# A change to a kernel

A Trainium2 kernel in Tile for eight cores. Each change is traced through the code before it is run; then its result is given, and at the end why.

## The inputs

From the reference program:

~~~python
D_MODEL = 1024
BATCH = 1
SEQ = 2048
DEPTH = 1
N_BRANCH = 4
BRANCH_W = D_MODEL // 2
DN_HEADS = 4
DN_DK = BRANCH_W // DN_HEADS
DN_DV = BRANCH_W // DN_HEADS
DN_CHUNK = 64
CONV_W = 4
GM_GROUPS = 4
GM_CH = BRANCH_W // GM_GROUPS
GM_CHUNK = 128
SW_HEADS = 8
SW_KV_HEADS = 2
SW_HD = BRANCH_W // SW_HEADS
SW_WINDOW = 128
SW_BLOCK = 128
MEM_LEN = 256
XM_HEADS = 4
XM_HD = BRANCH_W // XM_HEADS
EPS = 1e-6
NEG_INF = -1e30
IN_SPLITS = [
    3 * BRANCH_W,
    BRANCH_W,
    DN_HEADS,
    DN_HEADS,
    2 * BRANCH_W,
    BRANCH_W,
    SW_HEADS * SW_HD,
    SW_KV_HEADS * SW_HD,
    SW_KV_HEADS * SW_HD,
    BRANCH_W,
    XM_HEADS * XM_HD,
    BRANCH_W,
    N_BRANCH * D_MODEL,
]
D_IN = sum(IN_SPLITS)
kernel_name = "hybrid_parallel_gated_deltanet_gmlp_swa_memory"
_drawn_inputs = setup_float32
def setup_float32(seed: int = 0) -> dict:
    key = jax.random.key(0)
    ks = jax.random.split(key, 20)
    f32 = jnp.float32
    nrm = lambda k, shape, scale: jax.random.normal(k, shape, f32) * scale
    dt = jnp.exp(jax.random.uniform(ks[8], (DEPTH, DN_HEADS), f32,
                                    math.log(1e-3), math.log(1e-1)))
    return {
        "x": nrm(ks[0], (BATCH, SEQ, D_MODEL), 1.0),
        "mem": nrm(ks[1], (BATCH, MEM_LEN, D_MODEL), 1.0),
        "norm_pre": 1.0 + nrm(ks[2], (DEPTH, D_MODEL), 0.1),
        "norm_post": 1.0 + nrm(ks[3], (DEPTH, D_MODEL), 0.1),
        "norm_mem": 1.0 + nrm(ks[4], (DEPTH, D_MODEL), 0.1),
        "w_in": nrm(ks[5], (DEPTH, D_MODEL, D_IN), D_MODEL ** -0.5),
        "conv_w": nrm(ks[6], (DEPTH, CONV_W, 3 * BRANCH_W), CONV_W ** -0.5),
        "a_log": jnp.log(jax.random.uniform(ks[7], (DEPTH, DN_HEADS), f32, 1.0, 16.0)),
        "dt_bias": dt + jnp.log(-jnp.expm1(-dt)),
        "dn_norm": 1.0 + nrm(ks[9], (DEPTH, DN_DV), 0.1),
        "gm_norm": 1.0 + nrm(ks[10], (DEPTH, BRANCH_W), 0.1),
        "spatial_w": nrm(ks[11], (DEPTH, GM_GROUPS, GM_CHUNK, GM_CHUNK), GM_CHUNK ** -0.5),
        "spatial_b": 1.0 + nrm(ks[12], (DEPTH, GM_GROUPS, GM_CHUNK), 0.1),
        "sinks": nrm(ks[13], (DEPTH, SW_HEADS), 1.0),
        "w_mem_kv": nrm(ks[14], (DEPTH, D_MODEL, 2 * BRANCH_W), D_MODEL ** -0.5),
        "w_up": nrm(ks[15], (DEPTH, N_BRANCH, BRANCH_W, D_MODEL), BRANCH_W ** -0.5),
        "w_out": nrm(ks[16], (DEPTH, D_MODEL, D_MODEL), D_MODEL ** -0.5),
    }
def setup_float32(seed=0):
    import zlib
    import numpy as np
    out = dict(_drawn_inputs(seed))
    spreads = {}
    factors = {'norm_mem': 6.586, 'sinks': 64.0, 'dn_norm': 3.648, 'gm_norm': 8.0, 'spatial_b': 6.146}
    for name, (base, spread) in spreads.items():
        noise = np.random.default_rng([zlib.crc32(name.encode()), seed]).standard_normal(out[name].shape)
        drawn = base * np.exp(spread * noise) if base else spread * noise
        out[name] = __import__('jax').numpy.asarray(drawn.astype(out[name].dtype))
    for name, factor in factors.items():
        out[name] = (out[name] * factor).astype(out[name].dtype)
    return out
def setup_inputs():
    return {k: jnp.asarray(v).astype(jnp.bfloat16) for k, v in setup_float32(0).items()}
~~~

## The kernel

This version passes the check below. Parts that the changes do not touch are left out, as marked.

~~~python
from contextlib import ExitStack
import ml_dtypes
import numpy as np
import concourse.bass as bass
from concourse import mybir
from concourse.kernels.custom_comms.operand import get_peer_info
from concourse.libnrt import PhysicalAddress, logical_to_physical_core_id
F32 = mybir.dt.float32
BF = mybir.dt.bfloat16
U8 = mybir.dt.uint8
ALU = mybir.AluOpType
ACT = mybir.ActivationFunctionType
AX = mybir.AxisListType
EPS = 1e-6
NEG = -1e30
RG = [list(range(8))]
G0 = 5896
def input_shard_spec():
    return {"w_mem_kv": (None, None, ("core_a", "core_b", "hbm"))}
def _constants():
    p = np.arange(128)
    bf = ml_dtypes.bfloat16
# ... lines 23 to 45 left out
def kernel(tc, ins, outs):
    nc = tc.nc
    out = outs[0]
    V, S, G, T, SY = nc.vector, nc.scalar, nc.gpsimd, nc.tensor, nc.sync
# ... lines 50 to 58 left out
    PS = bass.MemoryType.PSUM
    es = ExitStack()
    with es:
        es.enter_context(tc.manual_schedule())
        cst = es.enter_context(tc.tile_pool(name="cst", bufs=1))
        wp = es.enter_context(tc.tile_pool(name="wp", bufs=5))
        act = es.enter_context(tc.tile_pool(name="act", bufs=1))
        tmp = es.enter_context(tc.tile_pool(name="tmp", bufs=2))
        pp = es.enter_context(tc.tile_pool(name="pp", bufs=1, space=PS))
        def mmb(name, shape=(128, 512), dt=F32):
            return pp.tile(list(shape), dt, name=name, tag="mm", bufs=3)
        def dnb(name, shape=(128, 512), dt=F32):
            return pp.tile(list(shape), dt, name=name, tag="dn", bufs=3)
        def axb(name, shape=(128, 512), dt=F32):
            return pp.tile(list(shape), dt, name=name, tag="ax", bufs=2)
        def t2k(name, shape, dt=BF):
            return tmp.tile(list(shape), dt, name=name, tag="t2k", bufs=4)
        warm = cst.tile([128, 512], BF, name="warm")
        V.memset(warm[:], 0.0)
        cb = cst.tile([128, 640], BF, name="cb")
        S.dma_start(out=cb[:], in_=cb_d[:, :])
        rows = cst.tile([65, 128], BF, name="rows")
        S.dma_start(out=rows[48:56, :], in_=ins["norm_pre"][0].rearrange("(k p) -> k p", p=128))
        S.preload_act_table_set("natural_log_exp_and_others")
        S.dma_start(out=rows[0:48, :], in_=ins["conv_w"][0].rearrange("j (t p) -> (j t) p", p=128))
        S.dma_start(out=rows[56:64, :], in_=ins["norm_mem"][0].rearrange("(k p) -> k p", p=128))
        S.dma_start(out=rows[64:65, :], in_=ins["dn_norm"][0:1, :])
# ... lines 86 to 88 left out
        att = es.enter_context(tc.tile_pool(name="att", bufs=1))
        early = ers.enter_context(tc.tile_pool(name="early", bufs=1))
        xt = early.tile([128, 3, 1024], BF, name="xt")
        def slab(c0, n=512):
            w = wp.tile([128, 8, n], BF, name="wslab", tag="w")
            SY.dma_start(out=w[:], in_=w_in[:, :, c0:c0 + n])
            return w
# ... lines 96 to 99 left out
        flag = cst.tile([128, 1], F32, name="flag")
        SY.dma_start(out=flag[:], in_=flag_d[bass.ds(pid * 128, 128), :])
        dtb = cst.tile([128, 4], BF, name="dtb")
        G.dma_start(out=dtb[:], in_=ins["dt_bias"][0:1, :].to_broadcast([128, 4]))
        alog = cst.tile([128, 4], BF, name="alog")
        G.dma_start(out=alog[:], in_=ins["a_log"][0:1, :].to_broadcast([128, 4]))
        e0 = cst.tile([128, 128], BF, name="e0")
        G.memset(e0[:], 0.0)
        G.memset(e0[0:1, :], 1.0)
        onesb = cst.tile([128, 128], BF, name="onesb")
        G.memset(onesb[:], 1.0 / 128.0)
        one1 = cst.tile([128, 1], BF, name="one1")
        G.memset(one1[:], 1.0)
        bsr = cst.tile([128, 512], BF, name="bsr")
        G.memset(bsr[:], 0.0)
        kz = att.tile([128, 2, 2, 384], BF, name="kz")
        G.memset(kz[:], 0.0)
        pidv = V.partition_id()
        second, third, done = [], [], set()
        pend, late = [], []
        def flush(everything=False):
            work = late[:] + pend[:]
            late.clear()
            pend.clear()
            for f in work:
                f()
            if everything and (late or pend):
                flush(True)
        cnt = {'b': 0, 's': 0, 'r': 0}
        def bulk():
            cnt['b'] += 1
            flush()
            return next(fill, None) is not None
        def step():
            cnt['s'] += 1 if second or third else 0
            if second and next(second[0], None) is None:
                second.clear()
            elif not second and third and next(third[0], None) is None:
                third.clear()
        def run(chain, odd=1):
            for r, n in enumerate(chain):
                step()
                for _ in range((odd if r % 2 else 1) if n is None else n):
                    bulk()
        wps = dnb("wps")
        for _ in range(11):
            T.matmul(wps[:], lhsT=warm[:, 0:128], rhs=warm[:], start=True, stop=True)
        ss = act.tile([128, 3], F32, name="ss")
        rr = act.tile([128, 3], F32, name="rr")
        hT = act.tile([128, 8, 384], BF, name="hT")
        pv = cst.tile([128, 65], F32, name="pv")
        convf = pv[:, 0:48].rearrange("p (j t) -> p j t", j=4)
        gpf, gmf, dnn = pv[:, 48:56], pv[:, 56:64], pv[:, 64:65]
        def xsum(t, dve=False):
            junk = t2k("junk", (128, 1024))
            if dve:
                V.scalar_tensor_tensor(out=junk[:], in0=xt[:, t, :], scalar=1.0, in1=xt[:, t, :], op0=ALU.mult, op1=ALU.mult, accum_out=ss[:, t:t + 1])
            else:
                S.activation(out=junk[:], in_=xt[:, t, :], func=ACT.Square, accum_out=ss[:, t:t + 1])
        def xrms(t):
            S.activation(out=rr[:, t:t + 1], in_=ss[:, t:t + 1], func=ACT.Ln, scale=1.0 / 1024, bias=EPS)
            S.activation(out=rr[:, t:t + 1], in_=rr[:, t:t + 1], func=ACT.Exp, scale=-0.5)
            if t == 0:
                V.tensor_mul(rr[:, 0:1], rr[:, 0:1], flag[:])
        def dummy(n):
            for _ in range(n):
                T.matmul(wps[:], lhsT=warm[:, 0:128], rhs=warm[:], start=True, stop=True)
        def xscale(t):
            V.tensor_scalar_mul(xt[:, t, :], xt[:, t, :], rr[:, t:t + 1])
# ... lines 169 to 198 left out
        def small(name, shape=(128, 2, 4)):
            return act.tile(list(shape), F32, name=name)
# ... lines 201 to 207 left out
        S.activation(out=nea[:], in_=alog[:], func=ACT.Exp)
        V.tensor_scalar_max(beta[:], bap[:, :, 0:4], -80.0)
        S.activation(out=beta[:], in_=beta[:], func=ACT.Exp, scale=-1.0)
        V.tensor_tensor(yv[:], bap[:, :, 4:8], dtb[:].unsqueeze(1).to_broadcast([128, 2, 4]), ALU.add)
        V.scalar_tensor_tensor(out=ay[:], in0=yv[:], scalar=-1.0, in1=yv[:], op0=ALU.mult, op1=ALU.max)
        S.activation(out=ay[:], in_=ay[:], func=ACT.Exp, scale=-1.0)
        S.activation(out=ay[:], in_=ay[:], func=ACT.Ln, bias=1.0)
        V.tensor_scalar_add(beta[:], beta[:], 1.0)
        V.reciprocal(beta[:], beta[:])
        V.scalar_tensor_tensor(out=sp[:], in0=yv[:], scalar=0.0, in1=ay[:], op0=ALU.max, op1=ALU.add)
        V.scalar_tensor_tensor(out=gg[:], in0=sp[:], scalar=-1.0, in1=nea[:].unsqueeze(1).to_broadcast([128, 2, 4]), op0=ALU.mult, op1=ALU.mult)
        xrms(0)
        S.preload_act_table_set("gelu_apprx_tanh_and_others")
        zs = {}
        def proj(w, i, evac, box, off=0):
            j = i % 2
            if j == 0:
                box[0] = mmb("psz", (128, 2, 256))
            ps = box[0]
            for k in range(8):
                T.matmul(ps[:, j, :], lhsT=w[:, k, off + i * 128:off + (i + 1) * 128], rhs=hT[:, k, 128:384], start=(k == 0), stop=(k == 7))
            if j == 1:
                pend.append(lambda: evac(i - 1, ps))
        def proj4(c0, evac, w=None, off=0):
            box = [None]
            if w is None:
                w = slab(c0)
            for i in range(4):
                proj(w, i, evac, box, off)
                yield 1
        def gmuv():
            yield from proj4(2056, lambda i, ps: S.activation(out=gu[:, i:i + 2, :], in_=ps[:], func=ACT.Gelu_apprx_tanh), wgu, 8)
            w = slab(2056 + 512)
            for t in range(2):
                ps = mmb("psgv")
                def evac(t=t, ps=ps):
                    S.activation(out=vn[:, t, :], in_=ps[:], func=ACT.Gelu_apprx_tanh)
                    junk = t2k("junk", (128, 512))
                    V.scalar_tensor_tensor(out=junk[:], in0=vn[:, t, :], scalar=1.0, in1=vn[:, t, :], op0=ALU.mult, op1=ALU.mult, accum_out=vs[:, t:t + 1])
# ... lines 247 to 252 left out
        vn = att.tile([128, 2, 512], BF, name="vn")
        gu = att.tile([128, 4, 256], BF, name="gu")
        vs = act.tile([128, 2], F32, name="vs")
# ... lines 256 to 264 left out
        dn = dns.enter_context(tc.tile_pool(name="dn", bufs=1))
        ghi = act.tile([128, 8], BF, name="ghi")
        glo = act.tile([128, 8], BF, name="glo")
# ... lines 268 to 270 left out
        gbc = dn.tile([128, 2, 8, 128], BF, name="gbc")
        for i, gx in enumerate((ghi, glo)):
            G.tensor_copy(gbc[:, i], gx[:].unsqueeze(2).to_broadcast([128, 8, 128]))
        Tm = dn.tile([128, 2, 4, 128], BF, name="Tm")
        TT = dn.tile([128, 2, 4, 128], BF, name="TT")
        for m in (Tm, TT):
            G.tensor_copy(m[:].rearrange("p t h c -> p (t h) c"), ident.unsqueeze(1).to_broadcast([128, 8, 128]))
        def zproj2(nm, c0):
            z = act.tile([128, 4, 256], BF, name="z" + nm)
            zs[nm] = z
            def evac(i, ps):
                th = t2k("th", (128, 2, 256))
                S.activation(out=th[:], in_=ps[:], func=ACT.Tanh, scale=0.5)
                late.append(lambda: V.scalar_tensor_tensor(out=z[:, i:i + 2, :], in0=th[:], scalar=1.0, in1=ps[:], op0=ALU.add, op1=ALU.mult))
            yield from proj4(c0, evac)
        mall = act.tile([128, 8, 256], BF, name="mall")
        qkv = dn.tile([128, 12, 256], BF, name="qkv")
        def taps(cacc, ps, ti):
            V.tensor_scalar_mul(cacc, ps[:, 0:256], convf[:, 0, ti:ti + 1])
            for j in range(1, 4):
                V.scalar_tensor_tensor(out=cacc, in0=ps[:, j:j + 256], scalar=convf[:, j, ti:ti + 1], in1=cacc, op0=ALU.mult, op1=ALU.add)
        def convmm(w, i, ps):
            for k in range(8):
                T.matmul(ps[:], lhsT=w[:, k, i * 128:(i + 1) * 128], rhs=hT[:, k, 125:384], start=(k == 0), stop=(k == 7))
        def conv(base):
            w = slab(base * 128)
            for i in range(4):
                ti = base + i
                ps = mmb("cps", (128, 259))
                convmm(w, i, ps)
                def evac(ps=ps, ti=ti):
                    cacc = t2k("cacc", (128, 256), F32)
                    taps(cacc[:], ps, ti)
                    th = t2k("th", (128, 256))
                    S.activation(out=th[:], in_=cacc[:], func=ACT.Tanh)
                    late.append(lambda: V.scalar_tensor_tensor(out=qkv[:, ti, :], in0=th[:], scalar=1.0, in1=cacc[:], op0=ALU.add, op1=ALU.mult))
                pend.append(evac)
                yield 1
        kacc = dn.tile([128, 4, 256], F32, name="kacc")
        kth = att.tile([128, 4, 256], BF, name="kth", tag="Pm", bufs=2)
        memt = att.tile([128, 2, 1024], BF, name="memt", tag="lg")
        wk = slab(512)
        for i in range(4):
            ps = dnb("kps", (128, 259))
            convmm(wk, i, ps)
            taps(kacc[:, i, :], ps, 4 + i)
            if i % 2:
                S.activation(out=kth[:, i - 1:i + 1, :], in_=kacc[:, i - 1:i + 1, :], func=ACT.Tanh)
            bulk()
            if i % 2:
                V.scalar_tensor_tensor(out=qkv[:, 3 + i:5 + i, :], in0=kth[:, i - 1:i + 1, :], scalar=1.0, in1=kacc[:, i - 1:i + 1, :], op0=ALU.add, op1=ALU.mult)
        flush(True)
        ksq = t2k("ksq", (128, 4, 256))
        V.tensor_mul(ksq[:], qkv[:, 4:8, :], qkv[:, 4:8, :])
        blk = cst.tile([128, 2, 7, 64], U8, name="blk")
        G.dma_start(out=blk[:].rearrange("p a b c -> p (a b c)"), in_=blk_d[:, :])
        G.dma_start(out=memt[:], in_=mem.rearrange("(t p) d -> p t d", p=128))
        qsw = att.tile([128, 4, 256], BF, name="qsw")
        qxm = att.tile([128, 4, 256], BF, name="qxm")
        vd = att.tile([128, 3, 2, 2, 64], BF, name="vd")
        ms2 = act.tile([128, 2], F32, name="ms2")
        gt = act.tile([128, 8, 4, 256], BF, name="gt")
        mT = act.tile([128, 8, 256], BF, name="mT")
        gmn = cst.tile([128, 512], BF, name="gmn")
        wsn = cst.tile([128, 4, 128], BF, name="wsn")
        sw0 = cst.tile([128, 256], BF, name="sw0")
        sinks = cst.tile([128, 8], BF, name="sinks")
        sinkf = act.tile([128, 8], F32, name="sinkf")
        gpost = cst.tile([128, 1024], BF, name="gpost")
        def memkv():
            memT = att.tile([128, 8, 256], BF, name="memT", tag="PTm")
            for t in range(2):
                junk = t2k("junk", (128, 1024))
                S.activation(out=junk[:], in_=memt[:, t, :], func=ACT.Square, accum_out=ms2[:, t:t + 1])
            S.activation(out=ms2[:], in_=ms2[:], func=ACT.Ln, scale=1.0 / 1024, bias=EPS)
            S.activation(out=ms2[:], in_=ms2[:], func=ACT.Exp, scale=-0.5)
            S.activation(out=vs[:], in_=vs[:], func=ACT.Ln, scale=1.0 / 512, bias=EPS)
            S.activation(out=vs[:], in_=vs[:], func=ACT.Exp, scale=-0.5)
            for t in range(2):
                V.tensor_scalar_mul(memt[:, t, :], memt[:, t, :], ms2[:, t:t + 1])
            yield 1
            yield 1
            wm = wp.tile([128, 8, 128], BF, name="wm", tag="w")
            SY.dma_start(out=wm[:], in_=ins["w_mem_kv"][0].rearrange("(k p) n -> p k n", p=128))
            yield 1
            yield 1
            for t in range(2):
                tp = axb("tpm", (128, 8, 128), BF)
                for k in range(8):
                    T.transpose(tp[:, k, :], memt[:, t, k * 128:(k + 1) * 128], ident)
                V.tensor_tensor(memT[:, :, t * 128:(t + 1) * 128], tp[:], gmf.unsqueeze(2).to_broadcast([128, 8, 128]), ALU.mult)
                yield 1
            yield 1
            mps = axb("mps", (128, 256))
            for k in range(8):
                T.matmul(mps[:], lhsT=wm[:, k, :], rhs=memT[:, k, :], start=(k == 0), stop=(k == 7))
            mkv = act.tile([128, 256], BF, name="mkv")
            S.copy(mkv[:], mps[:])
            with tc.collective(replica_groups=RG, shared_outs=[mall[:]], sems=1) as cc:
                (recv,) = cc.sems
                inc = cc.remote_dma_broadcast_einops(mall[:], mkv[:], remote_sem=recv, repeat="R p f -> S p R f")
                cc.wait_inc(recv, inc, acquire=[mall[:]])
            yield 1
        def swkv():
            w = slab(4104, 256)
            ps = mmb("psk", (128, 384))
            for k in range(8):
                T.matmul(ps[:], lhsT=w[:, k, 0:128], rhs=hT[:, k, :], start=(k == 0), stop=(k == 7))
            def ek():
                for kv in range(2):
                    for par in range(2):
                        S.copy(kz[par * 64:par * 64 + 64, kv, par, :], ps[kv * 64:kv * 64 + 64, :])
            pend.append(ek)
            yield 1
            ps2 = mmb("psv", (128, 3, 128))
            for t in range(3):
                for k in range(8):
                    T.matmul(ps2[:, t, :], lhsT=hT[:, k, t * 128:(t + 1) * 128], rhs=w[:, k, 128:256], start=(k == 0), stop=(k == 7))
            def ev():
                for r_ in range(2):
                    S.copy(vd[:, :, :, r_, :], ps2[:].rearrange("p t (v c) -> p t v c", v=2))
            pend.append(ev)
            yield 1
        def gmlp():
# ... lines 395 to 397 left out
            wsT = att.tile([128, 4, 128], BF, name="wsT")
# ... lines 399 to 413 left out
        def gate(n):
            for hf in range(2):
                yield from proj4(G0 + n * 1024 + hf * 512, lambda i, ps: S.activation(out=gt[:, hf * 4 + i:hf * 4 + i + 2, n, :], in_=ps[:], func=ACT.Tanh, scale=0.5))
        def swa():
            V.tensor_copy(sinkf[:], sinks[:])
            PTc = att.tile([128, 2, 2, 4, 2, 128], BF, name="PTc")
            for t in range(2):
                msk = sw0[:] if t == 0 else cb[:, 384:640]
                for i2 in range(2):
                    lg = att.tile([128, 4, 256], F32, name="lg", tag="lg")
                    mx = tmp.tile([128, 4], F32, name="mx")
                    sm_ = tmp.tile([128, 4], F32, name="sm_")
                    es_ = tmp.tile([128, 4], F32, name="es_")
                    sk = sinkf[:, i2 * 4:i2 * 4 + 4]
                    for i in range(2):
                        ps = axb("pss", (128, 2, 256))
                        for par in range(2):
                            T.matmul(ps[:, par, :], lhsT=qsw[:, i2 * 2 + i, t * 128:(t + 1) * 128], rhs=kz[:, i2, par, t * 128:t * 128 + 256], start=True, stop=True)
                        for par in range(2):
                            h = i * 2 + par
                            V.tensor_tensor_reduce(out=lg[:, h, :], in0=ps[:, par, :], in1=msk, scale=1.0, scalar=sk[:, h:h + 1], op0=ALU.add, op1=ALU.max, accum_out=mx[:, h:h + 1])
                        if i == 0:
                            yield 1
                    V.tensor_sub(es_[:], sk, mx[:])
                    V.tensor_scalar_mul(mx[:], mx[:], -1.0)
                    yield 1
                    Pm = att.tile([128, 4, 256], BF, name="Pm", tag="Pm", bufs=2)
                    for h in range(4):
                        S.activation(out=Pm[:, h, :], in_=lg[:, h, :], func=ACT.Exp, bias=mx[:, h:h + 1], accum_out=sm_[:, h:h + 1])
                    S.activation(out=es_[:], in_=es_[:], func=ACT.Exp)
                    yield 1
                    V.tensor_add(sm_[:], sm_[:], es_[:])
                    V.reciprocal(sm_[:], sm_[:])
                    for h in range(4):
                        V.tensor_scalar_mul(Pm[:, h, :], Pm[:, h, :], sm_[:, h:h + 1])
                    yield 1
                    tp = axb("tps", (128, 2, 2, 2, 128), BF)
                    for b in range(2):
                        for i in range(2):
                            for par in range(2):
                                T.transpose(tp[:, b, i, par, :], Pm[:, i * 2 + par, b * 128:(b + 1) * 128], ident)
                    S.copy(PTc[:, t, :, i2 * 2:i2 * 2 + 2, :, :].rearrange("p b i r q -> p b (i r q)"), tp[:].rearrange("p b i r q -> p b (i r q)"))
                    yield 1
            while "c" not in done:
                yield 1
            for i in range(4):
                ps = axb("pso", (128, 2, 2, 128))
                for t in range(2):
                    for b in range(2):
                        T.matmul(ps[:, t].rearrange("p r q -> p (r q)"), lhsT=vd[:, t + b, i // 2].rearrange("p r c -> p (r c)"), rhs=PTc[:, t, b, i].rearrange("p r q -> p (r q)"), start=(b == 0), stop=(b == 1))
                for par in range(2):
                    pr = slice(par * 64, par * 64 + 64)
                    z = zs["c"][pr, i, :].rearrange("p (t q) -> p t q", t=2)
                    V.scalar_tensor_tensor(out=z, in0=ps[pr, :, par, :], scalar=0.5, in1=z, op0=ALU.mult, op1=ALU.mult)
                yield 1
        def xm():
            mv = att.tile([128, 2, 512], BF, name="mv")
# ... lines 471 to 476 left out
            PTm = att.tile([128, 2, 4, 256], BF, name="PTm", tag="PTm")
            xsc = 128.0 ** -0.5
            for t in range(2):
                Pm = att.tile([128, 4, 256], BF, name="Pmm", tag="Pm", bufs=2)
                mx = tmp.tile([128, 4], F32, name="mxm")
                sm_ = tmp.tile([128, 4], F32, name="smm")
# ... lines 483 to 515 left out
        def load_up(n):
            wu = wp.tile([128, 4, 1024], BF, name="wup", tag="w")
            SY.dma_start(out=wu[:], in_=ins["w_up"][0, n].rearrange("(c p) d -> p c d", p=128))
            wup[n] = wu
        yb = {1: "b", 2: "c", 3: "m", 0: "a"}
        def up(n, t=None):
            if n not in wup:
                load_up(n)
            step_d, ts_ = (2, slice(0, 256)) if t is None else (4, slice(t * 128, (t + 1) * 128))
            for d in range(0, 8, step_d):
                ps = mmb("psu", (128, step_d, 512 // step_d))
                for j in range(step_d):
                    for c in range(4):
                        T.matmul(ps[:, j, :], lhsT=wup[n][:, c, (d + j) * 128:(d + j + 1) * 128], rhs=zs[yb[n]][:, c, ts_], start=(c == 0), stop=(c == 3))
                def evac(ps=ps, d=d):
                    m, g = mT[:, d:d + step_d, ts_], gt[:, d:d + step_d, n, ts_]
                    if n == 1:
                        V.scalar_tensor_tensor(out=m, in0=g, scalar=1.0, in1=ps[:], op0=ALU.add, op1=ALU.mult)
                    else:
                        pr = t2k("pr", (128, step_d, 512 // step_d))
                        V.scalar_tensor_tensor(out=pr[:], in0=g, scalar=1.0, in1=ps[:], op0=ALU.add, op1=ALU.mult)
                        V.tensor_add(m, m, pr[:])
                pend.append(evac)
                yield 1
        def both(a, b, na=1, nb=1):
            live = True
            while live:
                live = False
                for g, m in ((a, na), (b, nb)):
                    for _ in range(m):
                        v = next(g, None)
                        if v is not None:
                            live = True
                            yield v
        def bulk_stream():
            G.dma_start(out=gmn[:], in_=ins["gm_norm"][0:1, :].to_broadcast([128, 512]))
            G.dma_start(out=wsn[:], in_=ins["spatial_w"][0].rearrange("g p q -> p g q"))
            G.dma_start(out=bsr[0:1, :], in_=ins["spatial_b"][0:1].rearrange("o g p -> o (g p)"))
            SY.dma_start(out=sw0[:], in_=sw0_d[bass.ds(pid * 128, 128), :])
            G.dma_start(out=sinks[:], in_=ins["sinks"][0:1, :].to_broadcast([128, 8]))
            G.dma_start(out=gpost[:], in_=ins["norm_post"][0:1, :].to_broadcast([128, 1024]))
            yield from proj4(3592, lambda i, ps: S.mul(qsw[:, i:i + 2, :], ps[:], 0.125))
            yield from swkv()
            flush(True)
            second.append(memkv())
            yield from proj4(4872, lambda i, ps: S.copy(qxm[:, i:i + 2, :], ps[:]))
            flush(True)
            S.preload_act_table_set("exp_and_others")
            third.append(attn())
            yield from both(conv(8), gate(1), 1, 2)
            flush(True)
            done.add("v")
            yield from zproj2("b", 3080)
            flush(True)
            done.add("b")
            yield from both(conv(0), gate(2), 1, 2)
            flush(True)
            done.add("q")
            yield from zproj2("c", 4360)
            flush(True)
            done.add("c")
            yield from zproj2("m", 5384)
            flush(True)
            done.add("m")
            yield from gate(3)
            yield from zproj2("a", 1536)
            yield from gate(0)
            print('MS up2',cnt,bool(second),bool(third))
            while second or third:
                step()
            print('MS up2 go',cnt)
            yield from up(1)
            yield from up(2)
            yield from up(3, 0)
        def attn():
            sw = swa()
            for _ in range(6):
                yield next(sw)
            def rest():
                while "b" not in done:
                    yield 1
                yield from gmlp()
                yield from xm()
            yield from both(sw, rest())
        fill = bulk_stream()
        qs = act.tile([128, 4, 256], BF, name="qs")
        aT = act.tile([128, 2, 4, 128], BF, name="aT")
        uw = act.tile([128, 2, 4, 256], BF, name="uw")
        Qt = act.tile([128, 2, 4, 128], BF, name="Qt")
        A0, A0T, A1T, B0 = (act.tile([128, 4, 128], BF, name=n) for n in ("A0", "A0T", "A1T", "B0"))
        xch = act.tile([128, 2, 4, 128], BF, name="xch")
        lk, ff, rk, irk, eg = small("lk"), small("ff"), small("rk"), small("irk"), small("eg")
        bc, nb, dl, kdl = small("bc"), small("nb"), small("dl"), small("kdl")
        def chain():
# ... lines 610 to 616 left out
            S.activation(out=lk[:], in_=sm[:, 0:8].rearrange("p (t h) -> p t h", t=2), func=ACT.Ln, bias=EPS)
            S.activation(out=rk[:], in_=lk[:], func=ACT.Exp, scale=-0.5)
            S.activation(out=irk[:], in_=lk[:], func=ACT.Exp, scale=0.5)
            gcv = sm[:, 8:16].rearrange("p (t h) -> p t h", t=2)
            S.activation(out=eg[:], in_=gcv, func=ACT.Exp)
            V.scalar_tensor_tensor(out=ff[:], in0=lk[:], scalar=0.5, in1=gcv, op0=ALU.mult, op1=ALU.add)
            V.tensor_mul(bc[:], beta[:], rk[:])
            V.tensor_scalar_mul(nb[:], bc[:], -1.0)
            yield None
            EB = dn.tile([128, 2, 4, 128], BF, name="EB")
            DD = dn.tile([128, 2, 4, 128], BF, name="DD")
            for t in range(2):
# ... lines 629 to 632 left out
                V.tensor_sub(kdl[:, t, :], gB[:, :, 127], ff[:, t, :])
                Dx = t2k("Dx", (128, 4, 128), F32)
                for h in range(4):
                    V.scalar_tensor_tensor(out=Dx[:, h, :], in0=gB[:, h, :], scalar=ff[:, t, h:h + 1], in1=decay, op0=ALU.subtract, op1=ALU.add)
                S.activation(out=EB[:, t], in_=gB[:], func=ACT.Exp)
                S.activation(out=dl[:, t, :], in_=gB[:, :, 127], func=ACT.Exp)
                yield None
                S.activation(out=DD[:, t], in_=Dx[:], func=ACT.Exp)
            S.activation(out=kdl[:], in_=kdl[:], func=ACT.Exp)
            Nn = dn.tile([128, 2, 4, 128], BF, name="Nn")
            for t in range(2):
                ts_ = slice(t * 128, (t + 1) * 128)
                kk = dnb("kk", (128, 4, 128))
                for h in range(4):
                    T.matmul(kk[:, h, :], lhsT=qkv[:, 4 + h, ts_], rhs=qkv[:, 4 + h, ts_], start=True, stop=True)
                for h in range(4):
                    V.scalar_tensor_tensor(out=Nn[:, t, h, :], in0=kk[:, h, :], scalar=nb[:, t, h:h + 1], in1=DD[:, t, h, :], op0=ALU.mult, op1=ALU.mult)
                yield None
            kd = dn.tile([128, 2, 4, 128], BF, name="kd")
            vk = dn.tile([128, 2, 4, 2, 128], BF, name="vk")
            def side():
                bcst = lambda a, t: a[:, t, :].unsqueeze(2).to_broadcast([128, 4, 128])
                for t in range(2):
                    kt = axb("kt", (128, 4, 128), BF)
                    for h in range(4):
                        T.transpose(kt[:, h, :], qkv[:, 4 + h, t * 128:(t + 1) * 128], ident)
                    V.tensor_tensor(vk[:, t, :, 1, :], kt[:], bcst(eg, t), ALU.mult)
                    V.tensor_tensor(kd[:, t], kt[:], bcst(kdl, t), ALU.mult)
                    yield 1
                while "v" not in done:
                    yield 1
                for t in range(2):
                    kt = axb("vt", (128, 4, 128), BF)
                    for h in range(4):
                        T.transpose(kt[:, h, :], qkv[:, 8 + h, t * 128:(t + 1) * 128], ident)
                    V.tensor_tensor(vk[:, t, :, 0, :], kt[:], bcst(irk, t), ALU.mult)
                    yield 1
                while "q" not in done:
                    yield 1
                for t in range(2):
                    ts_ = slice(t * 128, (t + 1) * 128)
                    kq = axb("kq", (128, 4, 128))
                    for h in range(4):
                        T.matmul(kq[:, h, :], lhsT=qkv[:, 4 + h, ts_], rhs=qkv[:, h, ts_], start=True, stop=True)
                    V.tensor_mul(aT[:, t], kq[:], DD[:, t])
                    yield 1
                S.activation(out=qs[:], in_=qkv[:, 0:4, :], func=ACT.Square, scale=0.128)
                G.tensor_mul(EB[:].rearrange("p t h c -> p h t c"), EB[:].rearrange("p t h c -> p h t c"), qkv[:, 0:4, :].rearrange("p h (t c) -> p h t c", t=2))
                yield 1
            sd = side()
            def half(ap, b, which):
                return ap.rearrange("p h (n two b) -> p h n two b", two=2, b=b)[:, :, :, which, :]
            def predicate(dst, src, b, lv, which):
                m = blk[:, which, lv, :].rearrange("p (n b) -> p n b", b=b)
                V.copy_predicated(half(dst, b, which), m.unsqueeze(1).to_broadcast([128, 4, 64 // b, b]), src)
            Yt = {}
            for lv in range(7):
                b = 1 << lv
                for t in range(2):
# ... lines 692 to 697 left out
                    else:
                        Yt[t] = dn.tile([128, 4, 128], BF, name="Y", bufs=2)
# ... lines 700 to 705 left out
                for t in range(2):
                    Y = Yt[t]
                    Z = dnb("Z", (128, 2, 4, 64))
# ... lines 709 to 714 left out
                    predicate(TT[:, t], Z[:, 1].rearrange("p h (n b) -> p h n b", b=b), b, lv, 1)
                    yield None
            while next(sd, None) is not None:
                yield None
            for t in range(2):
                for hp in range(2):
                    up_ = dnb("up_", (128, 2, 256))
                    for j in range(2):
                        h = hp * 2 + j
                        T.matmul(up_[:, j, :], lhsT=TT[:, t, h, :], rhs=vk[:, t, h].rearrange("p a c -> p (a c)"), start=True, stop=True)
                    V.tensor_tensor(uw[:, t, hp * 2:hp * 2 + 2, :], up_[:], bc[:, t, hp * 2:hp * 2 + 2].unsqueeze(2).to_broadcast([128, 2, 256]), ALU.mult)
                yield None
            for hp in range(2):
                m0 = dnb("m0", (128, 2, 256))
                for j in range(2):
                    h = hp * 2 + j
                    T.matmul(m0[:, j, :], lhsT=kd[:, 0, h, :], rhs=uw[:, 0, h, :], start=True, stop=True)
                S.copy(B0[:, hp * 2:hp * 2 + 2, :], m0[:, :, 0:128])
                for j in range(2):
                    h = hp * 2 + j
                    V.scalar_tensor_tensor(out=A0[:, h, :], in0=ident, scalar=dl[:, 0, h:h + 1], in1=m0[:, j, 128:256], op0=ALU.mult, op1=ALU.subtract)
            m1 = dnb("m1", (128, 4, 128))
# ... lines 737 to 750 left out
            for t in range(2):
                aw = dnb("aw", (128, 4, 128))
                for h in range(4):
                    T.matmul(aw[:, h, :], lhsT=uw[:, t, h, 128:256], rhs=aT[:, t, h, :], start=True, stop=True)
                V.tensor_sub(Qt[:, t], EB[:, t], aw[:])
            m1 = dnb("m1", (128, 4, 128))
            for h in range(4):
                T.matmul(m1[:, h, :], lhsT=uw[:, 0, h, 128:256], rhs=kd[:, 0, h, :], start=True, stop=True)
            for h in range(4):
                V.scalar_tensor_tensor(out=A0T[:, h, :], in0=ident, scalar=dl[:, 0, h:h + 1], in1=m1[:, h, :], op0=ALU.mult, op1=ALU.subtract)
        for _ in range(4):
            bulk()
        run(chain(), 2)
        print('MS',0,cnt,bool(second),bool(third))
        dns.close()
        exs = ExitStack()
        ex = exs.enter_context(tc.tile_pool(name="ex", bufs=1))
        xall = ex.tile([128, 8, 1024], BF, name="xall")
# ... lines 769 to 772 left out
        Sall = ex.tile([128, 8, 512], BF, name="Sall")
        G.memset(Sall[:, 0, :], 0.0)
        for _ in range(8):
            step()
            bulk()
        Sin = act.tile([128, 2, 512], BF, name="Sin")
# ... lines 779 to 800 left out
        wo = []
        for hf in range(2):
            wo_ = wp.tile([128, 4, 1024], BF, name="wo", tag="w")
            SY.dma_start(out=wo_[:], in_=ins["w_out"][0].rearrange("(k p) d -> p k d", p=128)[:, hf * 4:hf * 4 + 4, :])
            wo.append(wo_)
        xr = act.tile([128, 2, 1024], BF, name="xr")
# ... lines 807 to 843 left out
        fin = es.enter_context(tc.tile_pool(name="fin", bufs=1))
        every = fin.tile([128, 2, 8, 1024], BF, name="every")
        res = act.tile([128, 2, 1024], BF, name="res")
        ov = out[0].rearrange("(r t p) d -> t p r d", t=2, p=128)
        groups = ((1, 2), (4, 5), (3, 6), (7,))
        cc = es.enter_context(tc.collective(replica_groups=RG, shared_outs=[every[:]], sems=8))
        rms = {}
        def out_mm(t):
            po = [(axb if t == 0 else mmb)("pof") for _ in range(2)]
            fs = act.tile([128, 2], F32, name="fs", bufs=2)
            junk = t2k("junk", (128, 1024))
            for hf in range(2):
                for k in range(8):
                    T.matmul(po[hf][:], lhsT=mT[:, k, t * 128:(t + 1) * 128], rhs=wo[k // 4][:, k % 4, hf * 512:(hf + 1) * 512], start=(k == 0), stop=(k == 7))
                S.activation(out=junk[:, hf * 512:hf * 512 + 512], in_=po[hf][:], func=ACT.Square, accum_out=fs[:, hf:hf + 1])
            rms[t] = po, fs
        def out_norm(t):
            po, fs = rms[t]
            V.tensor_scalar(fs[:, 0:1], fs[:, 0:1], 0.25 / 1024, EPS, op0=ALU.mult, op1=ALU.add)
            S.activation(out=fs[:, 1:2], in_=fs[:, 1:2], func=ACT.Ln, scale=0.25 / 1024, bias=fs[:, 0:1])
            S.activation(out=fs[:, 1:2], in_=fs[:, 1:2], func=ACT.Exp, scale=-0.5, bias=float(np.log(0.5)))
            ro = t2k("ro", (128, 1024))
            S.activation(out=ro[:, 512:1024], in_=po[1][:], func=ACT.Copy, scale=fs[:, 1:2])
            V.scalar_tensor_tensor(out=ro[:, 0:512], in0=po[0][:], scalar=fs[:, 1:2], in1=gpost[:, 0:512], op0=ALU.mult, op1=ALU.mult)
            V.tensor_mul(ro[:, 512:1024], ro[:, 512:1024], gpost[:, 512:1024])
            V.tensor_add(res[:, t, :], ro[:], xr[:, t, :])
        def deliver(t):
            for arm in tc.SwitchCoreId([mybir.EngineType.Pool, mybir.EngineType.SP]):
                rank, node = arm.logical % 8, arm.pa.node_id
                first = arm.logical - rank
                root = PhysicalAddress.from_phys(logical_to_physical_core_id(first, node), node_id=node)
                if rank:
                    to = get_peer_info(arm.pa, root)
                    cc.remote_dma(every[:, t, rank, :], res[:, t, :], remote_sem=cc.sems[t * 4 + [rank in g for g in groups].index(True)], pid=to.peer_pid, routing_id=to.peer_routing_id, dma_engine_mask=to.peer_dma_mask)
                else:
                    if t == 0:
                        cc.wait_entry_barrier(synchronizes=[every[:]])
                    SY.dma_start(out=ov[t][:, 0, :], in_=res[:, t, :])
                    for i, g in enumerate(groups):
                        total = 0
                        for r in g:
                            peer = PhysicalAddress.from_phys(logical_to_physical_core_id(first + r, node), node_id=node)
                            total += bin(get_peer_info(peer, arm.pa).peer_dma_mask).count("1")
                        cc.wait_inc(cc.sems[t * 4 + i], total, acquire=[every[:, t, r, :] for r in g])
                        st = g[-1] - g[0] if len(g) > 1 else 1
                        sl = slice(g[0], g[-1] + 1, st)
                        SY.dma_start(out=ov[t][:, sl, :], in_=every[:, t, sl, :])
# ... lines 891 to 907 left out
~~~

## The check

Each version is built for the chip and then run in the instruction-level simulator with its race detector on. The run must end, and the outputs must be finite and agree with the reference within bounds. A version can fail by a data race, a semaphore race, a deadlock, NaN or inf, wrong values, a read of memory that it has not written, or a refusal by the build. The simulator fills memory that was never written with NaN and refuses most reads of bytes that still belong to an earlier tile. Tile gives a tile its slot at its first write; tiles of one tag take their slots in the order in which the code first writes them, while other ready work may be reordered; a deadlock over slots is found when the kernel is built.

## Change 1, to the kernel above

~~~diff
--- before.py
+++ after.py
@@ -61,7 +61,7 @@
     with es:
         es.enter_context(tc.manual_schedule())
         cst = es.enter_context(tc.tile_pool(name="cst", bufs=1))
-        wp = es.enter_context(tc.tile_pool(name="wp", bufs=5))
+        wp = es.enter_context(tc.tile_pool(name="wp", bufs=6))
         act = es.enter_context(tc.tile_pool(name="act", bufs=1))
         tmp = es.enter_context(tc.tile_pool(name="tmp", bufs=2))
         pp = es.enter_context(tc.tile_pool(name="pp", bufs=1, space=PS))
@@ -72,7 +72,7 @@
         def axb(name, shape=(128, 512), dt=F32):
             return pp.tile(list(shape), dt, name=name, tag="ax", bufs=2)
         def t2k(name, shape, dt=BF):
-            return tmp.tile(list(shape), dt, name=name, tag="t2k", bufs=4)
+            return tmp.tile(list(shape), dt, name=name, tag="t2k", bufs=5)
         warm = cst.tile([128, 512], BF, name="warm")
         V.memset(warm[:], 0.0)
         cb = cst.tile([128, 640], BF, name="cb")
@@ -132,14 +132,13 @@
             return next(fill, None) is not None
         def step():
             cnt['s'] += 1 if second or third else 0
-            if second and next(second[0], None) is None:
-                second.clear()
-            elif not second and third and next(third[0], None) is None:
-                third.clear()
-        def run(chain, odd=1):
+            for g in (second, third):
+                if g and next(g[0], None) is None:
+                    g.clear()
+        def run(chain, pace=(1,)):
             for r, n in enumerate(chain):
                 step()
-                for _ in range((odd if r % 2 else 1) if n is None else n):
+                for _ in range(pace[r % len(pace)] if n is None else n):
                     bulk()
         wps = dnb("wps")
         for _ in range(11):
@@ -286,9 +285,10 @@
         mall = act.tile([128, 8, 256], BF, name="mall")
         qkv = dn.tile([128, 12, 256], BF, name="qkv")
         def taps(cacc, ps, ti):
-            V.tensor_scalar_mul(cacc, ps[:, 0:256], convf[:, 0, ti:ti + 1])
             for j in range(1, 4):
                 V.scalar_tensor_tensor(out=cacc, in0=ps[:, j:j + 256], scalar=convf[:, j, ti:ti + 1], in1=cacc, op0=ALU.mult, op1=ALU.add)
+        def tap0(cacc, ps, ti):
+            S.activation(out=cacc, in_=ps[:, 0:256], func=ACT.Copy, scale=convf[:, 0, ti:ti + 1])
         def convmm(w, i, ps):
             for k in range(8):
                 T.matmul(ps[:], lhsT=w[:, k, i * 128:(i + 1) * 128], rhs=hT[:, k, 125:384], start=(k == 0), stop=(k == 7))
@@ -300,19 +300,22 @@
                 convmm(w, i, ps)
                 def evac(ps=ps, ti=ti):
                     cacc = t2k("cacc", (128, 256), F32)
-                    taps(cacc[:], ps, ti)
-                    th = t2k("th", (128, 256))
-                    S.activation(out=th[:], in_=cacc[:], func=ACT.Tanh)
-                    late.append(lambda: V.scalar_tensor_tensor(out=qkv[:, ti, :], in0=th[:], scalar=1.0, in1=cacc[:], op0=ALU.add, op1=ALU.mult))
-                pend.append(evac)
-                yield 1
-        kacc = dn.tile([128, 4, 256], F32, name="kacc")
+                    tap0(cacc[:], ps, ti)
+                    def rest():
+                        taps(cacc[:], ps, ti)
+                        th = t2k("th", (128, 256))
+                        S.activation(out=th[:], in_=cacc[:], func=ACT.Tanh)
+                        late.append(lambda: V.scalar_tensor_tensor(out=qkv[:, ti, :], in0=th[:], scalar=1.0, in1=cacc[:], op0=ALU.add, op1=ALU.mult))
+                    pend.append(rest)
+                evac()
+                yield 1
+        kacc = dn.tile([128, 4, 256], F32, name="kacc", tag="kacc")
         kth = att.tile([128, 4, 256], BF, name="kth", tag="Pm", bufs=2)
-        memt = att.tile([128, 2, 1024], BF, name="memt", tag="lg")
         wk = slab(512)
         for i in range(4):
             ps = dnb("kps", (128, 259))
             convmm(wk, i, ps)
+            tap0(kacc[:, i, :], ps, 4 + i)
             taps(kacc[:, i, :], ps, 4 + i)
             if i % 2:
                 S.activation(out=kth[:, i - 1:i + 1, :], in_=kacc[:, i - 1:i + 1, :], func=ACT.Tanh)
@@ -324,6 +327,7 @@
         V.tensor_mul(ksq[:], qkv[:, 4:8, :], qkv[:, 4:8, :])
         blk = cst.tile([128, 2, 7, 64], U8, name="blk")
         G.dma_start(out=blk[:].rearrange("p a b c -> p (a b c)"), in_=blk_d[:, :])
+        memt = dn.tile([128, 2, 1024], BF, name="memt", tag="kacc")
         G.dma_start(out=memt[:], in_=mem.rearrange("(t p) d -> p t d", p=128))
         qsw = att.tile([128, 4, 256], BF, name="qsw")
         qxm = att.tile([128, 4, 256], BF, name="qxm")
@@ -346,6 +350,7 @@
             S.activation(out=ms2[:], in_=ms2[:], func=ACT.Exp, scale=-0.5)
             S.activation(out=vs[:], in_=vs[:], func=ACT.Ln, scale=1.0 / 512, bias=EPS)
             S.activation(out=vs[:], in_=vs[:], func=ACT.Exp, scale=-0.5)
+            done.add("ln")
             for t in range(2):
                 V.tensor_scalar_mul(memt[:, t, :], memt[:, t, :], ms2[:, t:t + 1])
             yield 1
@@ -557,9 +562,11 @@
             yield from proj4(3592, lambda i, ps: S.mul(qsw[:, i:i + 2, :], ps[:], 0.125))
             yield from swkv()
             flush(True)
+            yield from proj4(4872, lambda i, ps: S.copy(qxm[:, i:i + 2, :], ps[:]))
             second.append(memkv())
-            yield from proj4(4872, lambda i, ps: S.copy(qxm[:, i:i + 2, :], ps[:]))
             flush(True)
+            while "ln" not in done:
+                yield 1
             S.preload_act_table_set("exp_and_others")
             third.append(attn())
             yield from both(conv(8), gate(1), 1, 2)
@@ -583,14 +590,13 @@
             print('MS up2',cnt,bool(second),bool(third))
             while second or third:
                 step()
+                yield 0
             print('MS up2 go',cnt)
             yield from up(1)
             yield from up(2)
             yield from up(3, 0)
         def attn():
             sw = swa()
-            for _ in range(6):
-                yield next(sw)
             def rest():
                 while "b" not in done:
                     yield 1
@@ -622,7 +628,7 @@
             V.scalar_tensor_tensor(out=ff[:], in0=lk[:], scalar=0.5, in1=gcv, op0=ALU.mult, op1=ALU.add)
             V.tensor_mul(bc[:], beta[:], rk[:])
             V.tensor_scalar_mul(nb[:], bc[:], -1.0)
-            yield None
+            yield 2
             EB = dn.tile([128, 2, 4, 128], BF, name="EB")
             DD = dn.tile([128, 2, 4, 128], BF, name="DD")
             for t in range(2):
@@ -636,7 +642,7 @@
                     V.scalar_tensor_tensor(out=Dx[:, h, :], in0=gB[:, h, :], scalar=ff[:, t, h:h + 1], in1=decay, op0=ALU.subtract, op1=ALU.add)
                 S.activation(out=EB[:, t], in_=gB[:], func=ACT.Exp)
                 S.activation(out=dl[:, t, :], in_=gB[:, :, 127], func=ACT.Exp)
-                yield None
+                yield 2
                 S.activation(out=DD[:, t], in_=Dx[:], func=ACT.Exp)
             S.activation(out=kdl[:], in_=kdl[:], func=ACT.Exp)
             Nn = dn.tile([128, 2, 4, 128], BF, name="Nn")
@@ -647,7 +653,7 @@
                     T.matmul(kk[:, h, :], lhsT=qkv[:, 4 + h, ts_], rhs=qkv[:, 4 + h, ts_], start=True, stop=True)
                 for h in range(4):
                     V.scalar_tensor_tensor(out=Nn[:, t, h, :], in0=kk[:, h, :], scalar=nb[:, t, h:h + 1], in1=DD[:, t, h, :], op0=ALU.mult, op1=ALU.mult)
-                yield None
+                yield 2
             kd = dn.tile([128, 2, 4, 128], BF, name="kd")
             vk = dn.tile([128, 2, 4, 2, 128], BF, name="vk")
             def side():
@@ -722,7 +728,8 @@
                     for j in range(2):
                         h = hp * 2 + j
                         T.matmul(up_[:, j, :], lhsT=TT[:, t, h, :], rhs=vk[:, t, h].rearrange("p a c -> p (a c)"), start=True, stop=True)
-                    V.tensor_tensor(uw[:, t, hp * 2:hp * 2 + 2, :], up_[:], bc[:, t, hp * 2:hp * 2 + 2].unsqueeze(2).to_broadcast([128, 2, 256]), ALU.mult)
+                    for j in range(2):
+                        S.activation(out=uw[:, t, hp * 2 + j, :], in_=up_[:, j, :], func=ACT.Copy, scale=bc[:, t, hp * 2 + j:hp * 2 + j + 1])
                 yield None
             for hp in range(2):
                 m0 = dnb("m0", (128, 2, 256))
@@ -758,9 +765,9 @@
                 T.matmul(m1[:, h, :], lhsT=uw[:, 0, h, 128:256], rhs=kd[:, 0, h, :], start=True, stop=True)
             for h in range(4):
                 V.scalar_tensor_tensor(out=A0T[:, h, :], in0=ident, scalar=dl[:, 0, h:h + 1], in1=m1[:, h, :], op0=ALU.mult, op1=ALU.subtract)
-        for _ in range(4):
+        for _ in range(5):
             bulk()
-        run(chain(), 2)
+        run(chain(), (1, 2, 1, 1))
         print('MS',0,cnt,bool(second),bool(third))
         dns.close()
         exs = ExitStack()
@@ -852,9 +859,11 @@
             po = [(axb if t == 0 else mmb)("pof") for _ in range(2)]
             fs = act.tile([128, 2], F32, name="fs", bufs=2)
             junk = t2k("junk", (128, 1024))
+            for kh in range(2):
+                for hf in range(2):
+                    for k in range(kh * 4, kh * 4 + 4):
+                        T.matmul(po[hf][:], lhsT=mT[:, k, t * 128:(t + 1) * 128], rhs=wo[k // 4][:, k % 4, hf * 512:(hf + 1) * 512], start=(k == 0), stop=(k == 7))
             for hf in range(2):
-                for k in range(8):
-                    T.matmul(po[hf][:], lhsT=mT[:, k, t * 128:(t + 1) * 128], rhs=wo[k // 4][:, k % 4, hf * 512:(hf + 1) * 512], start=(k == 0), stop=(k == 7))
                 S.activation(out=junk[:, hf * 512:hf * 512 + 512], in_=po[hf][:], func=ACT.Square, accum_out=fs[:, hf:hf + 1])
             rms[t] = po, fs
         def out_norm(t):
@@ -864,9 +873,14 @@
             S.activation(out=fs[:, 1:2], in_=fs[:, 1:2], func=ACT.Exp, scale=-0.5, bias=float(np.log(0.5)))
             ro = t2k("ro", (128, 1024))
             S.activation(out=ro[:, 512:1024], in_=po[1][:], func=ACT.Copy, scale=fs[:, 1:2])
-            V.scalar_tensor_tensor(out=ro[:, 0:512], in0=po[0][:], scalar=fs[:, 1:2], in1=gpost[:, 0:512], op0=ALU.mult, op1=ALU.mult)
-            V.tensor_mul(ro[:, 512:1024], ro[:, 512:1024], gpost[:, 512:1024])
-            V.tensor_add(res[:, t, :], ro[:], xr[:, t, :])
+            if t == 0:
+                S.activation(out=ro[:, 0:512], in_=po[0][:], func=ACT.Copy, scale=fs[:, 1:2])
+                G.tensor_mul(ro[:], ro[:], gpost[:])
+                G.tensor_add(res[:, t, :], ro[:], xr[:, t, :])
+            else:
+                V.scalar_tensor_tensor(out=ro[:, 0:512], in0=po[0][:], scalar=fs[:, 1:2], in1=gpost[:, 0:512], op0=ALU.mult, op1=ALU.mult)
+                V.tensor_mul(ro[:, 512:1024], ro[:, 512:1024], gpost[:, 512:1024])
+                V.tensor_add(res[:, t, :], ro[:], xr[:, t, :])
         def deliver(t):
             for arm in tc.SwitchCoreId([mybir.EngineType.Pool, mybir.EngineType.SP]):
                 rank, node = arm.logical % 8, arm.pa.node_id
~~~

### Trace

1. The diff in order.
- `wp` goes from 5 to 6 slots and `t2k` from 4 to 5.
- `step` advances both `second` and `third`; `run` takes a tuple of paces.
- `taps` loses tap 0, which `tap0` does on ScalarE. `conv` runs `evac()` at once and pends `rest`.
- `kacc` gets a tag in `dn`, and `memt` moves from `att` tag "lg" to `dn` tag "kacc".
- `memkv` adds "ln" to `done`. `bulk_stream` projects `qxm` before appending `memkv`, then spins on "ln".
- The `up2` drain yields 0. `attn` loses its six lead steps.
- Three `yield None` become `yield 2`.
- `uw` is evacuated by two ScalarE copies per bank.
- There are 5 lead bulks instead of 4.
- `out_mm` is reordered by k halves. `out_norm(0)` uses ScalarE and GpSimd.

2. Space. The widest `w` tile appears to be `wgu`, used at offset 8 (520 columns, 8320 B), so six slots take 49920 B. `t2k` takes 5 × 2048 = 10240 B.
- Printed `cst` tiles sum to about 10048 B.
- `act` is about 67000 B: `gt` 16384, `z` 8192, `hT` 6144, eight 4 KiB entries counting A0..B0 together, the rest small or 2 KiB.
- `att` is 36352 B, with `PTc` 8192 the largest.
- `tmp` is about 10560 B.
- These give about 173900 B. On top sits either `fin` (32768 B) or `dn`: gbc 4096, Tm and TT 4096, qkv 6144, kacc 4096, EB, DD, Nn and kd 8192, vk 4096, Y 2048, again 32768 B.
- The printed total is near 206650 B. The Trainium skill's SBUF page gives about 208 KiB usable, 212992 B.
- Some 6 KiB remains for unprinted tiles. The total cannot be closed, but nothing printed exceeds the limit.

3. `tap0`: `S.activation(out=cacc, in_=ps[:, 0:256], func=ACT.Copy, scale=convf[:, 0, ti:ti + 1])`. The scale is a [128,1] fp32 SBUF operand, the input fp32 PSUM, the output fp32 SBUF. The Trainium skill's ScalarE page allows a per-partition pointer scale. `taps` then accumulates j = 1..3 onto `cacc`. In the K loop `tap0(kacc[:, i, :], ...)` stands directly before `taps(kacc[:, i, :], ...)`. In `conv`, `evac()` issues tap 0 and `rest` follows at the next flush. Both printed callers of `taps` seed the buffer first. ScalarE and VectorE share the bank, but they share the tiles too, so dependency tracking orders them.

4. Do closures in `conv` mix iterations? `rest` closes over locals of one `evac` call (`cacc`, `ps`, `ti`), and `ps` and `ti` are bound as defaults. The nested `late` lambda likewise sees its own `th`. Each is per call, so indices 8..11 and 0..3 land correctly.

5. Could `memt` overwrite a live `kacc`? Both are 4096 B in a one-slot tag. The last `kacc` reader is the i=3 product into `qkv[:, 6:8, :]`, emitted before `flush(True)` and before `memt`'s DMA. The slot release precedes that first write, with no cycle. `memt`'s last reads are the `memkv` transposes. `dns.close()` comes after the whole chain; step 6 places those transposes early.

6. Schedule, assuming no unprinted yield ahead of the first `yield 2`.
- Bulks 1–4 emit `qsw`; bulk 5 emits the K part of `swkv`.
- First `yield 2`: bulk 6 emits the V part; bulk 7 flushes and emits `qxm` unit 1.
- Dx t=0: bulks 8 and 9 emit units 2 and 3. Dx t=1: bulk 10 emits unit 4; bulk 11 appends `memkv`, flushes and spins.
- kk t=0: the next `step` runs `memkv` part 1, which sets "ln"; bulk 12 preloads the table and emits conv(8) unit 1.
- `memkv` then needs `step` 3 for `wm`, 5 and 6 for the transposes, 8 for `mps` and the collective. The seven-level loop alone yields many more times than that.

7. Can the "ln" spin hang the Python build? Each `yield 1` returns to `bulk`, and `run` calls `step` on every trip. `second` is appended before the spin. The five lead bulks never reach it. It ends after one step.

8. Does `t2k` admit a slot cycle? A tile held over a yield is Dx, read by `DD` after two bulks. By step 6, Dx t=0 and t=1 meet only `qxm` units, which take no `t2k`. If an unseen yield shifted the first `memkv` part into that window, two `junk`, one `cacc` and one `th` would follow Dx: four tiles, and five slots hold Dx plus four. A `cacc` lives from its bulk to the second flush after it. In `both(conv(8), gate(1), 1, 2)` the next `cacc` comes three bulks later. In the later `conv(0)` the pattern is the same. No cycle appears.

9. Does interleaving `memkv` with `attn` break shared tags? Within one `step` a `tpm` or `mps` is allocated, written and evacuated, and `pss`/`tps` likewise; `ax` has two slots and no such tile is held across a yield. `swa` now owns "lg", as `memt` left it. `memT` and `PTm` share a slot: `PTm` is written in `xm`, which follows "b" and `gmlp`. "b" needs 12 + 4 bulks plus a final resume after "ln", at most two per visible trip, so about step 9 at the earliest. `memkv` ends its work at step 8, and `gmlp` still lies between. `mall` is therefore written before `xm` reads it.

10. `wm` in tag `w`: between its DMA (step 3) and `mps` (step 8) at most about ten bulks pass, allocating conv(8), two gate slabs and perhaps none further. Six slots hold these without blocking on `wm`. The DMA queue order also stays consistent with earlier readers.

11. Early `swa` inputs: `qsw`, `kz` and `vd` evacuations are flushed before `third.append(attn())`; `sw0` and `sinks` DMAs are issued at the stream start. `zs["c"]` is guarded by `while "c" not in done`. `Pm` has two slots for two sequential consumers; each frees its tile before its next. The unprinted `xm` lines are not guessed at.

12. `yield 0` in the drain: `bulk` tests `is not None`, so 0 counts as live. `second` and `third` are not the generator being executed, so no re-entry arises. Some callers in the `scan` region are left out; a consumer looping on the return value still drains.

13. `uw`: `up_[:, j, :]` is [128,256], the output slice `uw[:, t, hp*2+j, :]` is [128,256], the scale `bc[:, t, h:h+1]` is [128,1] fp32. The same factor multiplies the same head as before.

14. `out_mm`: kh=0 runs k=0..3 for both halves, kh=1 runs k=4..7. `po[0]` and `po[1]` are separate 2 KiB tiles. Two open groups in one bank would clear each other's written bits per the Trainium skill's PSUM page, but each group has its own bank. `start` and `stop` fall at k=0 and k=7.

15. `out_norm(0)`: ScalarE evacuates both PSUM halves, so GpSimd sees only `ro`, `gpost`, `xr`, `res`, all SBUF. The Trainium skill's GPSIMD page warns of reads across cores; these elementwise reads stay on the same partitions. `res` is then read by `deliver(0)` as a tracked operand.

16. Weighing. The riskiest new access is `memt` in the `kacc` slot beside the reordered `memkv`, closed by the last `qkv` product preceding its DMA and by `memkv` finishing well before `dns.close()`. The residual doubt is the SBUF total and unprinted loop code. The forecast is a pass.

Verdict before the run: it passes the check (chance of passing: 77 in 100).

### Result

The version passed the check.

## Why change 1 passed

A near version deadlocked:

~~~text
concourse.bass_interp.DeadlockException: Deadlock detected!
Tile psz_736 (needed by I-737, InstMatmult from kernel.py::227) is waiting for a slot of tag 'mm' of pool 'pp' (bufs=3); all of that tag's slots are held by cps_657, cps_714, psz_670.
Tile wslab_1078 (needed by I-1079, InstDMACopy from kernel.py::94) is waiting for a slot of tag 'w' of pool 'wp' (bufs=6); all of that tag's slots are held by wm_732, wslab_1048, wslab_655, wslab_668, wslab_809, wslab_952.
Tile lg_690 (needed by I-697, InstCustomDveAnt from kernel.py::439) is waiting for a slot of tag 'lg' (without tag= or offset=, a tile's tag is its name) of pool 'att' (bufs=1); all of that tag's slots are held by memt_330.
[cut]
~~~

From that version to this one:

~~~diff
--- before.py
+++ after.py
@@ -307,10 +307,9 @@
                         S.activation(out=th[:], in_=cacc[:], func=ACT.Tanh)
                         late.append(lambda: V.scalar_tensor_tensor(out=qkv[:, ti, :], in0=th[:], scalar=1.0, in1=cacc[:], op0=ALU.add, op1=ALU.mult))
-                    late.append(rest)
-                pend.append(evac)
-                yield 1
-        kacc = dn.tile([128, 4, 256], F32, name="kacc")
+                    pend.append(rest)
+                evac()
+                yield 1
+        kacc = dn.tile([128, 4, 256], F32, name="kacc", tag="kacc")
         kth = att.tile([128, 4, 256], BF, name="kth", tag="Pm", bufs=2)
-        memt = att.tile([128, 2, 1024], BF, name="memt", tag="lg")
         wk = slab(512)
         for i in range(4):
@@ -329,4 +328,5 @@
         blk = cst.tile([128, 2, 7, 64], U8, name="blk")
         G.dma_start(out=blk[:].rearrange("p a b c -> p (a b c)"), in_=blk_d[:, :])
+        memt = dn.tile([128, 2, 1024], BF, name="memt", tag="kacc")
         G.dma_start(out=memt[:], in_=mem.rearrange("(t p) d -> p t d", p=128))
         qsw = att.tile([128, 4, 256], BF, name="qsw")
~~~

The weak spot is `for g in (second, third):`. It advances `memkv` and `swa` in alternation, where the earlier `elif not second and third` kept `swa` back until `memkv` had finished.

`swa` writes `lg`, a one-slot tag. It may do so before `memkv` has transposed `memt`, because those transposes come four yields after `done.add("ln")`. The line that keeps this right is `memt = dn.tile([128, 2, 1024], BF, name="memt", tag="kacc")`.

The near version still had `memt` under tag "lg". Its message names that pair: lg_690 waits for a slot held by memt_330. `memt` stays held until its transposes, which are emitted after wm_732, past I-697. `tc.manual_schedule()` keeps every engine's instructions in the written order, so the later `memT` products of `memkv` and the conv taps likely queue behind I-697 on VectorE, while the transposes likely stand behind I-737 on TensorE. The full mm and w tags in the message are then likely consequences.

In the passing version `memt` waits only for `kacc`, whose last reader, the product into `qkv[:, 6:8, :]`, stands earlier in the code. The rule comes from the check's text: a slot is given at the first write, and one-slot tiles follow code order.

The `late.append(rest)` edit in the same diff is likely not decisive; no run separates the two edits (not run).

On a chip. No chip run of this version is shown, and a pass in the simulator leaves that open.

The trace in hindsight. The forecast was right. Steps 5 and 9 decided it: 5 shows the `kacc` slot has an earlier last reader, and 9 notes "`swa` now owns "lg"". The trace did not follow what two live owners of "lg" would do, which the near run shows. Two statements are false. The first is in step 2: "eight 4 KiB entries counting A0..B0 together". The printed `act` tiles give six: `mall`, `mT`, `uw`, `xr`, `res` and the four 1 KiB tiles together. With five 2 KiB tiles the total still lands near 67000 B. The second is in step 10, that conv(8) and two gate slabs are allocated between `wm`'s DMA and `mps`: by step 6's own count bulks 12 and 13 ask for the conv(8) slab and the first gate slab two steps before `wm`, so only later slabs fall in that window. The result settles the doubts on the SBUF total, the "ln" spin and `t2k` slots for this build. Step 2's `wgu` width and step 6's count rested on left-out lines.

To carry over. When a change lets two generators advance in alternation where one had to finish first, list each one-slot tag they share, and check that the earlier tile's last reader is emitted before the later tile's first write.
